# A change to a kernel

A Trainium2 kernel in Tile. Each change is traced through the code before it is run; then its result is given, and at the end why.

## The inputs

From the reference program:

~~~python
D_MODEL = 1024
BATCH = 1
SEQ = 1024
DEPTH = 2
N_MIXERS = 4
ROPE_THETA = 500000.0
Q_BLOCK = 128
LN_EPS = 1e-5
RMS_EPS = 1e-6
MAX_POS_OFFSET = 4096
DIFF_HEADS = 8
DIFF_HEAD_DIM = 64
FOX_HEADS = 16
FOX_HEAD_DIM = 64
MLA_HEADS = 16
MLA_NOPE = 64
MLA_ROPE = 32
MLA_V = 64
MLA_Q_RANK = 384
MLA_KV_RANK = 256
MOBA_HEADS = 16
MOBA_HEAD_DIM = 64
MOBA_BLOCK = 256
MOBA_TOPK = 3
MOBA_Q_CHUNK = 32
PARTIAL_ROT = 64 // 4
D_FF = 2816
CONV_WIDTH = 3
DEEPNORM_ALPHA = (2 * DEPTH) ** 0.25
DEEPNORM_BETA = (8 * DEPTH) ** -0.25
kernel_name = 'hybrid_interleaved_diff_fox_mla_moba_convffn'
~~~

The reference program's inputs, by name, type and shape:

~~~text
x: float32 [1, 1024, 1024]
positions: int32 [1, 1024]
diff_w_qkv: float32 [1, 1024, 3072]
diff_lambda_q1: float32 [1, 64]
diff_lambda_k1: float32 [1, 64]
diff_lambda_q2: float32 [1, 64]
diff_lambda_k2: float32 [1, 64]
diff_subln_g: float32 [1, 128]
diff_w_o: float32 [1, 1024, 1024]
fox_w_in: float32 [1, 1024, 3088]
fox_b_f: float32 [1, 16]
fox_w_o: float32 [1, 1024, 1024]
mla_w_down: float32 [0, 1024, 672]
mla_q_norm_g: float32 [0, 384]
mla_kv_norm_g: float32 [0, 256]
mla_w_uq: float32 [0, 384, 1536]
mla_w_ukv: float32 [0, 256, 2048]
mla_w_o: float32 [0, 1024, 1024]
moba_w_qkv: float32 [0, 1024, 3072]
moba_w_o: float32 [0, 1024, 1024]
ffn_w_in: float32 [2, 1024, 5632]
ffn_conv_w: float32 [2, 3, 2816]
ffn_conv_b: float32 [2, 2816]
ffn_w_out: float32 [2, 2816, 1024]
ln1_g: float32 [2, 1024]
ln1_b: float32 [2, 1024]
ln2_g: float32 [2, 1024]
ln2_b: float32 [2, 1024]
~~~

## The kernel

This version passes the check below. Parts that the changes do not touch are left out, as marked.

~~~python
import math
from contextlib import ExitStack
from functools import partial
import numpy as np
import concourse.bass as bass
from concourse import mybir
F32 = mybir.dt.float32
F32R = mybir.dt.float32r
BF16 = mybir.dt.bfloat16
I32 = mybir.dt.int32
AF = mybir.ActivationFunctionType
ALU = mybir.AluOpType
AX = mybir.AxisListType
PSUM = bass.MemoryType.PSUM
DRAM = bass.MemoryType.DRAM
P = 128
S = 1024
D = 1024
KT = D // P
NP = 8
FF = 2816
NF = FF // P
DH = 64
ALPHA = math.sqrt(2.0)
LN_EPS = 1e-5
RMS_EPS = 1e-6
LAM_INIT = 0.2
BIG = 3.0e38
ROPE_THETA = 500000.0
AHEAD = 6
EARLY = 8
D_EV, D_ROT, D_CUT, D_TV = 1, 9, 14, 1
LAG, VLAG, W_C = 1, 0, 2
FL = 1
TR = ((0, 1), (2, 3, 4), (5, 6, 7), ())
PIN = 1
D_MV = 2
WARM, EARLY0 = 11, 4
D_RD = 4
PSF, PSN, PN17 = (0,), 3, 0
PN1, PN2, PN3 = 256, 0, 256
PF = (0, 0, 0, 0)
S2, S3 = 1, 0
M7, G4 = 15, 8
ORDER = (0, 2, 1, 3)
T_ST, N_R, N_A = 2, 4, 6
X0_A, X0_B, X1 = 1, 2.5, 12
W_V, FRAC = 1, 0
POOL_SUMS = (1, 2, 5, 6, 7)
class Trunk:
    def __init__(self, ctx, tc, ins, out):
        self.tc, self.nc = tc, tc.nc
        self.i, self.out = ins, out
        pool = lambda **k: ctx.enter_context(tc.tile_pool(**k))
        self.cp = pool(name="const", bufs=1)
        self.xp = pool(name="act", bufs=16)
        self.wp = pool(name="wgt", bufs=3)
        self.qp = pool(name="qkv", bufs=7)
        self.tp = pool(name="tmp", bufs=4)
        self.pp = pool(name="prob", bufs=5)
        self.tt = pool(name="probT", bufs=3)
        self.lp = pool(name="bcast", bufs=2)
        self.sp = pool(name="small", bufs=8)
        self.ps = pool(name="psS", bufs=2, space=PSUM)
        self.pm = pool(name="psM", bufs=4, space=PSUM)
        self.dr = pool(name="scr", bufs=1, space=DRAM)
        self.nid = 0
    def nm(self, s):
        self.nid += 1
        return f"{s}_{self.nid}"
    def small(self, w=1, tag="sm", bufs=8):
        return self.sp.tile([P, w], F32, tag=f"{tag}{w}", name=self.nm(tag), bufs=bufs)
    def tmp(self, dt=F32, pool=None, tag="t", **k):
        return (pool or self.tp).tile([P, 1024], dt, tag=tag, name=self.nm(tag), **k)
    def split(self, hi, lo, src, scale=None):
        nc = self.nc
        nc.scalar.activation(hi, src, AF.Copy, scale=1.0 if scale is None else scale)
        if scale is None:
            nc.vector.tensor_tensor(lo, src, hi.bitcast(F32), op=ALU.subtract)
        else:
            nc.vector.scalar_tensor_tensor(
                lo, src, scale, hi.bitcast(F32), op0=ALU.mult, op1=ALU.subtract)
    def mm3(self, out, wh, wl, xh, xl, start, stop, onto=False):
        mm = partial(self.nc.tensor.matmul, skip_group_check=onto)
        mm(out, wh, xh, start=start, stop=False)
        mm(out, wh, xl, start=False, stop=False)
        mm(out, wl, xh, start=False, stop=stop)
    def weight(self, src):
        return self.cut(self.fetch(src))
    def fetch(self, src):
        st = self.wp.tile([P, 1024], F32, tag="wst", name=self.nm("wst"), bufs=2)
        self.nc.sync.dma_start(st, src)
        return st
    def cut(self, st, alt=None):
        if alt:
            wh, wl = alt
        else:
            wh = self.wp.tile([P, 1024], F32R, tag="wh", name=self.nm("wh"))
            wl = self.wp.tile([P, 1024], F32R, tag="wl", name=self.nm("wl"))
        self.split(wh, wl, st)
        return wh, wl
    def consts(self):
        nc, cp, i = self.nc, self.cp, self.i
        self.ident = cp.tile([P, P], F32, name="ident")
        nc.sync.dma_start(self.ident, i["ident"])
        mask = self.spare()[:, :P]
        nc.sync.dma_start(mask, i["mask"])
        self.mask = cp.tile([P, 1024], BF16, name="mask")
        nc.gpsimd.memset(self.mask[:, :1024 - P], 0.0)
        nc.vector.tensor_scalar(self.mask[:, 1024 - P:], mask, -1.0, None, op0=ALU.mult)
        self.qz = [[cp.tile([P, P], F32R, name=f"qz{h}{b}") for b in range(2)] for h in range(2)]
        for h in range(2):
            for t in self.qz[h]:
                nc.gpsimd.memset(t[64 - 64 * h:128 - 64 * h, :].bitcast(F32), 0.0)
        self.nz = [0, 0]
        self.ones = cp.tile([P, P], F32, name="ones")
        nc.vector.memset(self.ones, 1.0)
        self.cw, self.cb = [], []
        for l in range(2):
            cw = cp.tile([P, NF, 3], F32, name=f"cw{l}")
            cb = cp.tile([P, NF], F32, name=f"cb{l}")
            nc.sync.dma_start(cw, i["cw"][l])
            nc.sync.dma_start(cb, i["cb"][l])
            self.cw.append(cw)
            self.cb.append(cb)
        self.eps_rms = cp.tile([P, 1], F32, name="eps_rms")
        nc.vector.memset(self.eps_rms, RMS_EPS)
        self.eps_ln = cp.tile([P, 1], F32, name="eps_ln")
        nc.vector.memset(self.eps_ln, LN_EPS)
        self.gsub = cp.tile([P, 1], F32, name="gsub")
        nc.sync.dma_start(self.gsub, i["subln"])
        nc.vector.tensor_scalar(self.gsub, self.gsub, (1.0 - LAM_INIT) * -0.5 / P, None, op0=ALU.mult)
    def lam(self):
        nc = self.nc
        lv = self.spare()[:, :4 * DH].rearrange("p (a d) -> p a d", a=4)
        nc.sync.dma_start(lv, self.i["lam"].broadcast_to([P, 4, DH]))
        d = self.cp.tile([P, 2], F32, name="lamd")
        for j in range(2):
            nc.vector.tensor_tensor(lv[:, 2 * j], lv[:, 2 * j], lv[:, 2 * j + 1], op=ALU.mult)
            nc.vector.tensor_reduce(d[:, j:j + 1], lv[:, 2 * j], axis=AX.X, op=ALU.add)
        nc.scalar.activation(d, d, AF.Exp)
        self.nlam = self.cp.tile([P, 1], F32, name="nlam")
        nc.vector.tensor_tensor(self.nlam, d[:, 1:2], d[:, 0:1], op=ALU.subtract)
        nc.vector.tensor_scalar(self.nlam, self.nlam, -LAM_INIT, None, op0=ALU.add)
    def spare(self, dt=F32):
        return self.qp.tile([P, 1024], dt, tag="q1", name=self.nm("sp"))
    def rope_angles(self):
        nc, q = self.nc, self.nc.gpsimd
        rot = self.rot = self.cp.tile([P, 2], F32, name="rot")
        nc.scalar.dma_start(rot, self.i["rot"])
        pos = self.spare(I32)[:, :P]
        nc.scalar.dma_start(pos, self.i["pos"])
        a = self.spare()
        self.angles = [a[:, j * P:j * P + P] for j in range(4)]
        self.tab = a[:, 2 * P:4 * P]
        return pos
# ... lines 157 to 175 left out
    def rope_tables(self):
# ... lines 177 to 181 left out
        tab = self.lp.tile([P, 1024], F32, tag="lg", name="rope")
        turns = tab.rearrange("p (k s j) -> p s k j", s=2, j=P)
        self.cos, self.sin = turns[:, 0], turns[:, 1]
        dr = self.dr.tile([64, 1024], F32, name="rope")
# ... lines 186 to 193 left out
    def exp_table(self):
        nc = self.nc
        with self.tc.tile_critical():
            nc.scalar.preload_act_table_set("natural_log_exp_and_others")
            for t in self.angles[2:]:
                nc.scalar.copy(t[:, :1], t[:, :1])
    def xtile(self, which):
        return self.xp.tile([P, 512], F32R, tag=which, name=self.nm(which))
    def load_x(self, c, kts=range(0, KT, 2)):
        for kt in kts:
            st = self.tmp(pool=self.pp, tag="p")
            self.nc.sync.dma_start(
                st.rearrange("p (k n) -> p k n", k=2),
                self.i["xT"][:, kt:kt + 2, c * 512:c * 512 + 512])
            for j in range(2):
                h, l = self.xtile("xh"), self.xtile("xl")
                self.split(h, l, st[:, j * 512:j * 512 + 512])
                self.xh[kt + j, c], self.xl[kt + j, c] = h, l
    def dense_steps(self, ps, wh, wl, c, m=P):
        for kt in range(KT):
            self.mm3(ps, wh[:, kt * m:kt * m + m], wl[:, kt * m:kt * m + m],
                     self.xh[kt, c], self.xl[kt, c], kt == 0, kt == KT - 1)
            yield
    def dense(self, *a):
        for _ in self.dense_steps(*a):
            pass
    def mbank(self):
        return self.pm.tile([P, 512], F32, tag="m", name=self.nm("m"))
    def sbank(self):
        return self.ps.tile([P, 1024], F32, tag="s", name=self.nm("s"))
    def qtile(self, par):
        return self.qp.tile([P, 1024], F32R, tag=f"q{par}", name=self.nm("q"))
    def split_q(self, par, src, lo, scale, sl):
        x, y = par
        self.split(x[:, sl], lo, src, scale)
        return x[:, sl], y[:, sl], lo
    def move_q(self, x, y, lo, l):
        dma = lambda d, s: self.nc.sync.dma_start(d.bitcast(F32), s.bitcast(F32))
        if l == 0:
            dma(y[64:128], x[64:128])
            dma(x[64:128], lo[0:64])
            dma(y[0:64], lo[64:128])
        else:
            dma(y[0:64], x[64:128])
            dma(x[64:128], lo[0:64])
            dma(y[64:128], lo[64:128])
    def split_k(self, par, src, sl):
        a, b, lo = [t[:, sl] for t in par[:3]]
        self.split(a, lo, src)
        return (a, b, lo, par[3][:, sl] if len(par) > 3 else None)
    def move_k(self, a, b, lo, lo1):
        dma = lambda d, s: self.nc.sync.dma_start(d.bitcast(F32), s.bitcast(F32))
        dma(b[0:64], a[64:128])
        dma(b[64:128], a[64:128])
        dma(a[64:128], a[0:64])
        if lo1 is not None:
            dma(lo1[0:64], lo[64:128])
    def after(self, n, fn, *args):
        self.queue.append([n, partial(fn, *args)])
    def later(self, fn, *args):
        if self.fill is None:
            fn(*args)
        else:
            self.after(D_MV, fn, *args)
    def step(self):
        next(self.fill, None)
        self.pulse()
    def pulse(self):
        for e in self.queue:
            e[0] -= 1
        due = [e for e in self.queue if e[0] <= 0]
        self.queue = [e for e in self.queue if e[0] > 0]
        for e in due:
            e[1]()
    def ahead(self, i):
        if i < len(self.slabs):
            self.stage[i] = self.fetch(self.slabs[i])
    def ready(self, i):
        if i < len(self.slabs):
            self.w[i] = self.cut(self.stage.pop(i))
    def first_loads(self, pos):
        nc = self.nc
        st = [self.wp.tile([P, 1024], F32, tag="wst", name=self.nm("wst"), bufs=2) for _ in range(2)]
        for s in range(2):
            self.w[s] = [self.wp.tile([P, 1024], F32R, tag=t, name=self.nm(t)) for t in ("wh", "wl")]
# ... lines 279 to 289 left out
    def warm(self):
        nc = self.nc
        w = self.spare(BF16)[:, :512]
        nc.vector.memset(w, 0.0)
        ps = self.mbank()
        for _ in range(WARM):
            nc.tensor.matmul(ps, w[:, :P], w, start=True, stop=True)
# ... lines 297 to 379 left out
    def result(self, l, s, c, ps, dst, t):
        sl = slice(c * 512, c * 512 + 512)
        if dst is not None:
            self.nc.scalar.activation(dst[:, sl], ps, AF.Copy, scale=-DH ** -0.5 if s == 0 else 1.0)
        elif s == 0:
            lo = self.tp.tile([P, 512], F32R, tag="sq", name=self.nm("ql"), bufs=1)
            self.later(self.move_q, *self.split_q(t[:2], ps, lo, -DH ** -0.5, sl), l)
        else:
            self.later(self.move_k, *self.split_k((*t[2:5], t[7]), ps, sl))
    def halves(self, dst, t, c):
        sl = slice(c * 512, c * 512 + 512)
        q, k = dst[0][:, sl], dst[1][:, sl]
        self.later(self.move_q, *self.split_q(t[:2], q, q.bitcast(F32R), None, sl), 0)
        self.later(self.move_k, *self.split_k(t[2:5], k, sl))
    def gather(self, dst, r, c, other=None):
        if "t" not in r:
            r["t"] = self.tmp()
        t = r["t"][:, c * 512:c * 512 + 512]
        for j, x in enumerate(dst[:2]):
            q = other if other and j else self.nc.sync
            for h in range(2):
                rows = 64 * j + 32 * h
                n = slice(c * 512 + h * 256, c * 512 + h * 256 + 256)
                q.dma_start(t[rows:rows + 32, :256], x[48:80, n])
                for y in range(2):
                    q.dma_start(t[rows + y:rows + 32:2, 256:], x[49 - y:80:2, n])
    def turn(self, dst, r, c):
        nc = self.nc
        t = r["t"][:, c * 512:c * 512 + 512]
        r1, r2 = [x.rearrange("p (k j) -> p k j", j=P) for x in (t[:, :256], t[:, 256:])]
        cs = slice(2 * c, 2 * c + 2)
        nc.vector.tensor_tensor(r2, r2, self.sin[:, cs], op=ALU.mult)
        nc.vector.tensor_tensor(r1, r1, self.cos[:, cs], op=ALU.mult)
        nc.vector.tensor_tensor(r2, r2, r1, op=ALU.add)
        for j, x in enumerate(dst[:2]):
            for h in range(2):
                rows = 64 * j + 32 * h
                nc.sync.dma_start(x[48:80, c * 512 + h * 256:c * 512 + h * 256 + 256], t[rows:rows + 32, 256:])
    def turn_v(self, l, g, vf, va, vb, wait=False):
        tb = self.mbank()
        for j in range(4):
            self.nc.tensor.transpose(tb[:, j * P:j * P + P],
                                     vf[:, (4 * g + j) * P:(4 * g + j + 1) * P], self.ident)
        if wait:
            self.after(D_TV, self.cut_v, l, g, tb, va, vb)
        else:
            self.cut_v(l, g, tb, va, vb)
    def cut_v(self, l, g, tb, va, vb):
        if l == 0:
            self.split(va[:, g * 512:g * 512 + 512], vb[:, g * 512:g * 512 + 512], tb)
        else:
            t3 = tb.rearrange("p (k d) -> p k d", k=4)
            v3 = [t.rearrange("p (k d) -> p k d", k=8)[:, 4 * g:4 * g + 4] for t in (va, vb)]
            for h in range(2):
                self.split(v3[h][:, :, 64 * h:64 * h + 64],
                           v3[h][:, :, 64 - 64 * h:128 - 64 * h], t3[:, :, 64 * h:64 * h + 64])
    def scores(self, q, kd, kl, h, qt, l):
# ... lines 437 to 444 left out
        for c in range((ln + 511) // 512):
            ks = slice(c * 512, min(ln, c * 512 + 512))
            nc.tensor.matmul(sb[:, ks], q[:, qt * P:qt * P + P], kd[:, ks], start=True, stop=False)
            nc.tensor.matmul(sb[:, ks], qz[:m], kl[:m, ks], start=False, stop=True)
        return sb, ln
    def top(self, sb, ln):
        mn = self.small(tag="nm")
        self.nc.vector.tensor_tensor_reduce(sb[:, :ln], sb[:, :ln], self.mask[:, 1024 - ln:], 1.0, BIG,
                                            ALU.add, ALU.min, mn)
        return mn
    def groups(self, p):
        return ((0, 4), (4, 8)) if p < NP - 1 else ((0, 4), (4, 6), (6, 8))
    def diff_jobs(self, p, t):
        jobs = []
        for q0, q1 in self.groups(p):
            pts = []
            for qt in range(q0, q1):
                pr = {}
                jobs += [(qt, partial(self.diff_scores, p, t, qt, j, pr, pts)) for j in range(2)]
            jobs[-1] += (Values(self, 0, p, q0, q1, pts, t),)
        return jobs
    def ptile(self, l, p, h, qt):
        if l == 0:
            src = "tttp" "pppt" if p == NP - 1 else "hlpp" "pppp"
        elif p < NP - 1:
            src = ("hlpp" "pptp", "pthl" "pptp")[h]
        else:
            src = ("ttpp" "pptp", "ttpp" "tptp")[h]
        k = src[qt]
        if k in "hl":
            return self.tmp(pool=self.wp, tag="w" + k)
        return self.tmp() if k == "t" else self.tmp(pool=self.pp, tag="p")
    def diff_scores(self, p, t, qt, j, pr, pts):
# ... lines 478 to 480 left out
        yield
        pt = self.tmp(pool=self.wp, tag="wst", bufs=2) if j else self.ptile(0, p, 0, qt)
        nc.scalar.activation(pt[:, :ln], sb[:, :ln], AF.Exp, bias=mn, scale=-1.0, accum_out=lsum)
        yield
        rs = self.small(tag="rs")
        nc.vector.reciprocal(rs, lsum)
        if j == 0:
            nc.vector.tensor_scalar(pt[:, :ln], pt[:, :ln], rs, None, op0=ALU.mult)
            pr["p"] = pt
        else:
            p0 = pr["p"][:, :ln]
            nc.vector.tensor_tensor(rs, rs, self.nlam, op=ALU.mult)
            nc.vector.scalar_tensor_tensor(p0, pt[:, :ln], rs, p0, op0=ALU.mult, op1=ALU.add)
            pts.append(pr["p"])
        yield
    def of_tile(self, p):
        if p not in self.ofs:
            self.ofs[p] = self.otile()
        return self.ofs[p]
    def diff_values(self, of, ob, q0, q1):
        nc, w = self.nc, (q1 - q0) * P
        osl = of[:, q0 * P:q1 * P]
        nc.scalar.copy(osl, ob[:, :w])
        rd = self.tp.tile([P, 512], F32, tag="sq", name=self.nm("sq"), bufs=1)[:, :w]
        nc.scalar.activation(rd, osl, AF.Square)
        for _ in range(1 + FL):
            yield
        ms = self.mbank()[:, :w]
        nc.tensor.matmul(ms, self.ones, rd, start=True, stop=True)
        nc.scalar.activation(rd, ms, AF.Ln, scale=1.0 / P, bias=self.eps_rms)
        nc.scalar.activation(rd, rd, AF.Exp, scale=-0.5)
        nc.vector.scalar_tensor_tensor(ms, ms, P * RMS_EPS, rd, op0=ALU.add, op1=ALU.mult)
        nc.vector.scalar_tensor_tensor(osl, osl, self.gsub, rd, op0=ALU.mult, op1=ALU.mult)
        nc.vector.tensor_tensor(ms, ms, rd, op=ALU.mult)
        nc.vector.scalar_tensor_tensor(osl, ms, -3.0 * P, osl, op0=ALU.add, op1=ALU.mult)
    def otile(self):
        return self.tp.tile([P, 1024], F32, tag="of", name=self.nm("of"), bufs=1)
    def gate_logits(self, c):
        nc = self.nc
        if c == 0:
            st = self.tmp()[:, :P]
            nc.sync.dma_start(st, self.i["wf"])
            self.wf = [self.cp.tile([P, 128], F32R, name=f"wf{j}") for j in range(2)]
            self.split(*self.wf, st)
            self.bf = self.cp.tile([16, 1], F32, name="bf")
            nc.sync.dma_start(self.bf, self.i["bf"])
            self.z = self.tmp()
            self.zd = self.dr.tile([16, 1024], F32, name="zd")
            self.tri = self.cp.tile([P, P], F32, name="tri")
# ... lines 530 to 536 left out
    def forget_gates(self):
        nc = self.nc
        nc.sync.dma_start(self.zd, self.z[:16])
        w = self.tmp(pool=self.pp, tag="p")
        z, e, u, l, c = [w[:, j * P:j * P + P] for j in range(5)]
        nc.sync.dma_start(z, self.zd.rearrange("h (b t) -> (h b) t", t=P))
        nc.vector.scalar_tensor_tensor(u, z, -1.0, z, op0=ALU.mult, op1=ALU.max)
        nc.scalar.activation(e, u, AF.Exp, scale=-1.0)
        nc.vector.tensor_scalar(u, e, 2.0, None, op0=ALU.add)
        nc.vector.reciprocal(u, u)
        nc.vector.tensor_tensor(e, e, u, op=ALU.mult)
        nc.vector.tensor_tensor(u, e, e, op=ALU.mult)
        nc.vector.tensor_scalar(l, u, 1.0 / 17, None, op0=ALU.mult)
        for k in (15, 13, 11, 9, 7, 5, 3, 1):
            nc.vector.scalar_tensor_tensor(l, l, 1.0 / k, u if k > 1 else e, op0=ALU.add, op1=ALU.mult)
        nc.vector.tensor_scalar(z, z, 0.0, None, op0=ALU.min)
        nc.vector.scalar_tensor_tensor(l, l, -2.0, z, op0=ALU.mult, op1=ALU.add)
        nc.vector.tensor_tensor_scan(c, self.ones, l, 0.0, op0=ALU.mult, op1=ALU.add)
        self.c, self.cw8 = c, w
    def forget_sums(self):
        nc, c = self.nc, self.c
        tb = self.mbank()
        nc.tensor.matmul(tb[:, 0:1], self.tri, c[:, P - 1:P], start=True, stop=True)
        nc.vector.tensor_scalar(c, c, tb[:, 0:1], None, op0=ALU.add)
        self.cd = self.dr.tile([2, 16, 1024], F32, name="cd")
        w = self.cw8
        hl = [w[:, j * P:j * P + P].bitcast(F32R) for j in (5, 6)]
        self.split(*hl, c)
        for j in range(2):
            nc.sync.dma_start(self.cd[j].rearrange("h (b t) -> (h b) t", t=P), hl[j].bitcast(F32))
    def load_c(self, p, t):
        for h in range(2):
            self.nc.sync.dma_start(t[(4, 7)[h]][64:66, :].bitcast(F32), self.cd[:, 2 * p + h, :])
    def fox_jobs(self, p, t):
        jobs = []
        for q0, q1 in self.groups(p):
            for h in range(2):
                pts = []
                jobs += [(qt, partial(self.fox_scores, p, h, t, qt, pts)) for qt in range(q0, q1)]
                jobs[-1] += (Values(self, 1, p, q0, q1, pts, t, h),)
        return jobs
    def fox_scores(self, p, h, t, qt, pts):
# ... lines 579 to 581 left out
        yield
        pt = self.ptile(1, p, h, qt)
        nc.scalar.activation(pt[:, :ln], sb[:, :ln], AF.Exp, bias=mn, scale=-1.0, accum_out=lsum)
        yield
        rs = self.small(tag="rs")
        nc.vector.reciprocal(rs, lsum)
        nc.vector.tensor_scalar(pt[:, :ln], pt[:, :ln], rs, None, op0=ALU.mult)
        pts.append(pt)
        yield
    def fox_values(self, of, ob, q0, q1, h):
        r, w = 64 * h, (q1 - q0) * P
        osl = of[r:r + 64, q0 * P:q1 * P]
        self.nc.scalar.copy(osl, ob[64 - r:128 - r, :w])
        yield
        self.nc.vector.tensor_tensor(osl, ob[r:r + 64, :w], osl, op=ALU.add)
    def attention(self, l):
        nc = self.nc
        self.od = self.dr.tile([NP, P, 1024], F32, name=f"od{l}")
        tiles = lambda p: [self.qtile((p + l) % 2) for _ in range(7)] + (
            [self.lp.tile([P, 1024], F32R, tag="lg", name=self.nm("kl"))] if l else [])
        self.slabs = [self.i[f"w{l}"][s * NP + p] for p in range(NP) for s in range(3)]
        self.slabs += [self.i[f"wo{l}"][k] for k in range(8)]
        self.w, self.stage, self.queue = {}, {}, []
# ... lines 605 to 611 left out
        self.first_pair(l, cur) if l else self.first_pair_rotary(cur)
        live, values = [], []
        for p in range(NP):
            nxt = tiles(p + 1) if p < NP - 1 else None
            if nxt is not None:
                self.fill, n = self.project(l, p + 1, nxt), 48
            else:
# ... lines 619 to 628 left out
            def steps(goal):
                nonlocal done
                while done < min(goal - 0.5, n):
                    self.step()
                    done += 1
            for job in jobs:
                live, values = self.tick(live, values, job)
                w = job[0] + 1 + W_C - (W_V * self.coming(values) if l == 0 else 0)
                acc += w
                goal = base + (n - base) * acc / total
                steps(done + (goal - done) * FRAC)
                values = self.tock(values)
                steps(goal)
            while done < n:
# ... lines 643 to 646 left out
        self.fill, n = self.out_late(l), 12
        while live or values:
            live, values = self.tick(live, values, None)
            values = self.tock(values)
            for _ in range(min(n, T_ST)):
                self.step()
                n -= 1
        for _ in range(n):
            self.step()
        self.load_o(7, self.ofs[NP - 1])
        for _ in self.fill:
            self.pulse()
    def tick(self, live, values, job):
        ready = []
        if job is not None:
            g = job[1]()
            next(g)
            live = live + [[g, 0, job[2] if len(job) > 2 else None]]
        for v in values:
            v.products()
        for v in values:
            v.evacuate()
        keep = []
        for e in live:
            e[1] += 1
            if e[1] == 1 + LAG:
                next(e[0])
            elif e[1] == 2 + LAG:
                next(e[0])
            if e[1] == 2 + LAG + VLAG:
                if e[2] is not None:
                    ready.append(e[2])
            else:
                keep.append(e)
        return keep, values + ready
    def coming(self, values):
        n = sum(v.left() for v in values)
        return min(n, 1 if values and values[0].l == 0 else 2)
    def tock(self, values):
        n = 1 if values and values[0].l == 0 else 2
        for v in values:
            n -= v.turn(n)
        for v in values:
            v.finish()
        return [v for v in values if not v.over]
    def accumulate(self, acc, ps, alpha):
        if alpha is None:
            self.nc.vector.tensor_tensor(acc, ps, acc, op=ALU.add)
        else:
            self.nc.vector.scalar_tensor_tensor(acc, acc, alpha, ps, op0=ALU.mult, op1=ALU.add)
    def fetch_o(self, l, k):
        t = self.lp.tile([P, 1024], F32, tag="lg", name=self.nm("og")) if l == 0 and k < 2 else self.tmp()
        self.nc.sync.dma_start(t, self.od[k])
        self.og[k] = t
    def load_o(self, k, src=None, cs=(0, 1)):
        src = self.og[k] if src is None else src
        for c in cs:
            self.oh[k, c], self.ol[k, c] = self.xtile("xh"), self.xtile("xl")
            self.split(self.oh[k, c], self.ol[k, c], src[:, c * 512:c * 512 + 512])
    def o_lhs(self, k, tt):
        ts = slice(tt % 4 * P, tt % 4 * P + P)
        return self.oh[k, tt // 4][:, ts], self.ol[k, tt // 4][:, ts]
    def acc_tiles(self, l, src):
        acc = []
        for tt in range(8):
            a = self.qp.tile([P, 1024], F32, tag=f"q{self.own}", name=self.nm("acc")) if tt < 7 else \
                self.tmp(pool=self.pp, tag="p")
            self.nc.sync.dma_start(a, src[tt])
            acc.append(a)
        return acc
    def accumulate(self, tt, n, ps, alpha, norm=None):
        a = self.acc[tt][:, n * 512:n * 512 + 512]
        self.nc.vector.scalar_tensor_tensor(
            a, a, alpha, ps, op0=ALU.mult, op1=ALU.add,
            **({} if norm is None else {"accum_out": norm.sums[:, tt, n:n + 1]}))
    def out_mm(self, ps, k, tt, n, first, last):
        wh, wl = self.w[24 + k]
        ns = slice(n * 512, n * 512 + 512)
        self.mm3(ps, *self.o_lhs(k, tt), wh[:, ns], wl[:, ns], k == first, k == last)
    def out_ahead(self, l, c):
        if c == 0:
            self.oh, self.ol, self.og = {}, {}, {}
            self.fetch_o(l, 0)
            self.after(8, self.load_o, 0, None, (0,))
        else:
            self.ahead(25)
            self.after(3, self.load_o, 0, None, (1,))
            self.after(4, self.fetch_o, l, 1)
            self.after(6, self.ready, 25)
            self.after(8, self.load_o, 1)
# ... lines 737 to 761 left out
    def out_late(self, l):
# ... lines 763 to 768 left out
        def finished(tt, n, ps):
            self.after(1, self.accumulate, tt, n, ps, 1.0, norm)
            if n:
                st = []
                self.after(2, lambda: st.append(norm.stats(tt)))
                self.after(N_R, lambda: norm.root(st[0]))
                self.after(N_A, lambda: norm.apply(st[0], tt))
        for k in range(4, 7):
# ... lines 777 to 779 left out
            if k == 4:
                self.w[31] = self.cut(self.stage.pop(31), [
                    self.tt.tile([P, 1024], F32R, tag="pt", name=self.nm("wa")) for _ in range(2)])
        for (tt, n), ps in bank.items():
# ... lines 784 to 786 left out
        for tt in range(2, 8):
# ... lines 788 to 799 left out
        self.w.clear()
    def transposes(self, acc, c, kts=range(KT), pair=False):
        for kt in kts:
            tb = self.sbank()[:, :512] if pair else self.mbank()
            for j in range(4):
                self.nc.tensor.transpose(tb[:, j * P:j * P + P],
                                         acc[4 * c + j][:, kt * P:kt * P + P], self.ident)
            h, l = self.xtile("xh"), self.xtile("xl")
            self.split(h, l, tb)
            self.xh[kt, c], self.xl[kt, c] = h, l
    def turned(self, kt, c):
        tb = self.mbank()
        for j in range(4):
            self.nc.tensor.transpose(tb[:, j * P:j * P + P],
                                     self.acc[4 * c + j][:, kt * P:kt * P + P], self.ident)
        return tb
    def x_first(self, kt):
        tb = self.turned(kt, 0)
        if kt % 2 == 0:
            self.xf[kt] = self.tmp(pool=self.pp, tag="p")
        self.nc.scalar.copy(self.x_raw(kt), tb)
        self.x_split(1 + kt // 4, kt % 4, tb)
    def x_raw(self, kt):
        return self.xf[kt - kt % 2][:, kt % 2 * 512:kt % 2 * 512 + 512]
# ... lines 824 to 827 left out
        def t1(i):
            if i % 2 == 0:
                sums.append(self.tmp())
            sub(s1(i), self.turned(i, 1), self.x_raw(i))
            self.x_split(5, i, s1(i))
        def t2(i):
            tb = self.turned(i + 4, 1)
            sub(s1(i), tb, s1(i))
            self.x_split(3, i, tb)
        def t3(i):
            sub(self.x_raw(i), s1(i), self.x_raw(i))
            self.x_split(7, i, self.x_raw(i))
        def t4(i):
            sub(self.x_raw(i + 4), self.x_raw(i + 4), s1(i))
            self.x_split(4, i, self.x_raw(i + 4))
# ... lines 843 to 848 left out
    def x_split(self, m, i, src):
        if m in (1, 3, 5, 7):
            h, l = self.xtile("xh"), self.xtile("xl")
        else:
            par = self.own if m == 6 or (m == 4 and i < 3) else 1 - self.own
            hl = self.qtile(par)
            h, l = hl[:, :512], hl[:, 512:]
        self.split(h, l, src)
        self.x[m, i] = h, l
    def up_operand(self, g, u, m):
        lo, hi = slice(0, 512), slice(512, 1024)
        tt = self.nc.vector.tensor_tensor
# ... lines 861 to 870 left out
        hl = self.wp.tile([P, 1024], F32R, tag="wh" if self.flip else "wl", name=self.nm("wo"))
        self.split(hl[:, :512], hl[:, 512:], src)
        return hl
    def up_steps(self, l, acc):
# ... lines 875 to 882 left out
        def make(f, m):
            d = st.setdefault(f, {})
            if m == 1:
                d["wg"] = self.tmp(pool=self.tt, tag="pt") if f == 2 else \
                    self.wp.tile([P, 1024], F32, tag="wst", name=self.nm("wg"), bufs=2)
                nc.sync.dma_start(d["wg"], self.i["wi"][l, f])
            elif m == 5:
                d["wu"] = self.tmp()
                nc.sync.dma_start(d["wu"], self.i["wi"][l, NF + f])
            d[m, "w"] = self.up_operand(d["wg"], d.get("wu"), m)
# ... lines 893 to 910 left out
        def take(f, m):
# ... lines 912 to 914 left out
            if m == 1:
                d["g"] = self.qp.tile([P, 1024], F32, tag=f"q{1 - self.own}", name=self.nm("sg")) \
# ... lines 917 to 924 left out
        def takes(f, m):
            if f == 2 and m in (1, 2):
                return
            take(f, m)
            if (f, m) == (1, 4):
                take(2, 1)
            elif (f, m) == (2, 5):
                take(2, 2)
            if m == 4 and f > 1:
                self.gated(l, f, st.pop(f))
            elif f == 2 and m in (6, 3):
                self.gated(l, m == 3, st.pop(m == 3))
        return [([partial(make, *x)], partial(product, *x), partial(takes, *x)) for x in seq]
    def ffn(self, l):
        return Ffn(self, self.up_steps(l, self.acc), *self.down_steps(l))
# ... lines 940 to 958 left out
        last = f > NF - 3
        e = (self.tmp() if last else g)[:, :512]
        nc.vector.tensor_tensor(e, t[:, :512], t[:, 512:], op=ALU.add)
        def adds():
            for out, x in ((self.ad[k][:, 512:], t[:, 512:]), (self.sd["6"][k], t[:, 512:]), (self.sd["3"][k], e)):
                nc.gpsimd.dma_start(out, x, accum_op=ALU.add)
# ... lines 965 to 971 left out
    def down_steps(self, l):
        nc = self.nc
        H = NF // 2
# ... lines 975 to 981 left out
        last = {outs[m]: m for m in seq}
        at = {}
        def when(i, fn, *args):
            at.setdefault(i, []).append(partial(fn, *args))
# ... lines 986 to 988 left out
        def strip(name, dt=F32):
            nonlocal n_h
            n_h += 1
            return self.xp.tile([P, 512], dt, tag=("xl", "xh")[n_h % 2], name=self.nm(name))
        def load_a(m, k):
            a[m, k] = strip("ha")
            nc.sync.dma_start(a[m, k], self.sd[str(m)][k] if m in (3, 6, 7) else
                              self.ad[k + (0 if m in (1, 5) else H)][:, lo if m < 3 else hi])
        def load_b(n, k):
            def load(t, r):
                b[r, k] = t
                nc.sync.dma_start(t, w[(r // 10 - 1) * H + k][:, lo if r % 10 == 1 else hi])
            if n < 0 and k % 2 == 0:
                self.pair = self.wp.tile([P, 1024], F32, tag="wst", name=self.nm("wb"), bufs=2) if k % 4 else \
                    self.tmp(pool=self.tt, tag="pt")
            for r in ((11,), (12, 22), (22, 12), (21,), (21,))[n]:
                load(self.pair[:, k % 2 * 512:k % 2 * 512 + 512] if n < 0 else strip("wb"), r)
        def sub(dst, x, y):
            nc.vector.tensor_tensor(dst, x, y, op=ALU.subtract)
            return dst
        def minus(dst, x, y):
            nc.vector.scalar_tensor_tensor(dst, x, -1.0, y, op0=ALU.mult, op1=ALU.subtract)
            return dst
        def weights(m, k):
            if m == 5:
                return sub(b[12, k], b[11, k], b[12, k])
            if m == 6:
                return minus(b[11, k], b[12, k], b[22, k])
            if m == 7:
                return sub(b[12, k], b[22, k], b[12, k])
            if m == 4:
                return minus(b[21, k], b[21, k], b[11, k])
            return b[{1: 11, 2: 21, 3: 22}[m], k]
        ops = {}
        n_a = 0
        def make(m, k):
# ... lines 1025 to 1027 left out
            else:
                self.flip = not self.flip
                bt = self.wp.tile([P, 1024], F32R, tag="wh" if self.flip else "wl", name=self.nm("wo"))
                j = n_a % 6
                n_a += 1
                at = self.qtile(1 - self.own) if j == 0 else \
                    self.tp.tile([P, 1024], F32R, tag="of", name=self.nm("oa"), bufs=1) if j == 1 else \
                    self.pp.tile([P, 1024], F32R, tag="p", name=self.nm("oa"))
# ... lines 1036 to 1061 left out
        def drain(m, j):
            r, c = outs[m]
            t = acc[4 * r + j][:, c * 512:c * 512 + 512]
            nc.vector.scalar_tensor_tensor(
                t, t, ALPHA if first[r, c] == m else 1.0, banks[m][j], op0=ALU.mult, op1=ALU.subtract,
                **({"accum_out": self.norm2.sums[:, 4 * r + j, c:c + 1]} if last[r, c] == m else {}))
            if m == 4:
                st.append(self.norm2.stats(4 + j))
# ... lines 1070 to 1080 left out
        LEAD, G = 10, 2
        steps, start = [], 0
        for n, ms in enumerate(passes):
            g = G4 if n == 3 else G
            groups = [(k,) for k in range(H - g)] + [tuple(range(H - g, H))]
            for ks in groups:
                for j, m in enumerate(ms):
                    mk = [(m, k) for k in ks] if n in (0, 3) else \
                        [(x, k) for k in ks for x in ms[::-1]] if j == 0 else []
                    steps.append(([partial(make, *x) for x in mk], partial(product, m, ks),
                                  partial(drain, m, 3) if ks[-1] == H - 1 and m != 4 else None))
            for k in range(H):
                i = start + (min(len(ms) * k, len(ms) * len(groups) - 1) - LEAD if n < 3 else k - 10)
                for m in ms:
                    when(i, load_a, m, k)
                when(i, load_b, n, k)
# ... lines 1097 to 1099 left out
        def load_acc(tt):
            acc.append(self.qp.tile([P, 1024], F32, tag=f"q{self.own}", name=self.nm("acc")) if tt < 7 else
                       self.tmp(pool=self.pp, tag="p"))
            self.acc = acc
        def half(tt, c):
            cs = slice(c * 512, c * 512 + 512)
            nc.sync.dma_start(acc[tt][:, cs], self.hs[tt][:, cs])
        for tt in range(8):
# ... lines 1108 to 1110 left out
        def norm():
            self.norm2 = Norm(self, acc, "ln2", l)
# ... lines 1113 to 1117 left out
        for tt in range(4):
# ... lines 1119 to 1122 left out
    def run(self):
        dram = lambda n, k: self.dr.tile([k, P, 1024], F32, name=n)
        self.hd, self.hs = dram("hd", 8), dram("hs", 8)
        self.ad = [self.dr.tile([P, 1024], F32, name=f"ad{f}") for f in range(NF)]
        self.sd = {r: [self.dr.tile([P, 512], F32, name=f"sd{r}{k}") for k in range(NF // 2)] for r in "673"}
        self.resid = self.i["x"].rearrange("(t p) d -> t p d", p=P)
        for l in range(2):
            self.own = (NP + l) % 2
            self.attention(l)
            self.ff.run()
            self.resid = self.hd
class Values:
    def __init__(self, k, l, p, q0, q1, pts, t, h=0):
        self.k, self.l, self.p, self.pts, self.h = k, l, p, pts, h
        self.q0, self.q1, self.per = q0, q1, 4 // (q1 - q0)
        self.last = q1 == 8 and h == l
        self.v = t[5 + h:6 + h] if l else t[5:7]
        self.kp, self.tb, self.hl, self.ob, self.end, self.over = 0, [], [], None, None, False
    def left(self):
        return -((self.kp - self.q1) // self.per)
    def turn(self, n):
        m = 0
        while m < n and self.kp < self.q1:
            self.turn_one()
            m += 1
        return m
    def turn_one(self):
        k, nc = self.k, self.k.nc
        tb, w, parts = k.mbank(), 0, []
        for kt in range(self.kp, self.kp + self.per):
            first = max(self.q0, kt)
            parts.append((kt, w, (first - self.q0) * P))
            for q in range(first, self.q1):
                nc.tensor.transpose(tb[:, w:w + P], self.pts[q - self.q0][:, kt * P:kt * P + P], k.ident)
                w += P
        self.tb.append((tb, w, parts))
        self.kp += self.per
    def evacuate(self):
        k = self.k
        for tb, w, parts in self.tb:
            hl = k.tt.tile([P, 1024], F32R, tag="pt", name=k.nm("pt"))
            k.split(hl[:, :w], hl[:, 512:512 + w], tb[:, :w])
            self.hl.append((hl, parts))
        self.tb = []
    def products(self):
        k, mm, width = self.k, self.k.nc.tensor.matmul, (self.q1 - self.q0) * P
        if self.hl and self.ob is None:
            self.ob = k.mbank()
        for hl, parts in self.hl:
            for kt, col, q in parts:
                n = width - q
                o, vs = self.ob[:, q:width], slice(kt * P, kt * P + P)
                h, l = hl[:, col:col + n], hl[:, 512 + col:512 + col + n]
                first, last = kt == 0, kt == self.q1 - 1
                if self.l == 0:
                    k.mm3(o, self.v[0][:, vs], self.v[1][:, vs], h, l, first, last)
                else:
                    mm(o, self.v[0][:, vs], h, start=first, stop=False)
                    mm(o, self.v[0][:, vs], l, start=False, stop=last)
                if last:
                    a = k.of_tile(self.p), self.ob, self.q0, self.q1
                    self.end = k.diff_values(*a) if self.l == 0 else k.fox_values(*a, self.h)
                    self.ob = None
        self.hl = []
    def finish(self):
        if self.end is not None and next(self.end, True):
            self.over = True
            if self.last and self.p < NP - 1:
                self.k.nc.sync.dma_start(self.k.od[self.p], self.k.ofs.pop(self.p))
class Ffn:
    def __init__(self, k, up, down, at):
        self.k, self.steps, self.at, self.up = k, up + down, at, len(up)
        self.makes, self.first, self.made = [], [], 0
        for mk, _, _ in self.steps:
            self.first.append(len(self.makes))
            self.makes += mk
    def make(self, n):
        while self.made < min(len(self.makes), n):
            self.made += 1
            self.makes[self.made - 1]()
    def run(self):
        self.k.x_second()
        last = None
        for i, (_, run, after) in enumerate(self.steps):
            for fn in self.at.get(i - self.up, ()):
# ... lines 1208 to 1212 left out
            run()
            if last is not None:
                last()
            last = after
        if last is not None:
            last()
class Norm:
    def __init__(self, k, acc, which, l):
        self.k, self.acc, self.which, self.l = k, acc, which, l
        nc = k.nc
        self.sums = k.sp.tile([P, 8, 2], F32, tag="sums", name=k.nm("sums"), bufs=2)
        self.g, self.b = [k.lp.tile([P, 1024], F32, tag="lg", name=k.nm("lg")) for _ in range(2)]
        nc.sync.dma_start(self.g, k.i[f"{which}_g"][l:l + 1].broadcast_to([P, 1024]))
        nc.sync.dma_start(self.b, k.i[f"{which}_b"][l:l + 1].broadcast_to([P, 1024]))
        nc.scalar.activation(self.g, self.g, AF.Copy, scale=-0.5)
        self.final = which == "ln2" and l == 1
    def norm(self, tt):
        st = self.stats(tt)
        self.root(st)
        self.apply(st, tt)
    def tiles(self, t0, n=1):
        k = self.k
        return (t0, [k.small(tag="nm") for _ in range(n)],
                *[k.small(n, f"n{j}", 4 if n == 1 else 1) for j in range(3)])
    def stats(self, tt, st=None):
        k, nc = self.k, self.k.nc
        st = self.tiles(tt) if st is None else st
        j = tt - st[0]
        nm, v = st[1][j], st[2][:, j:j + 1]
        nc.vector.tensor_scalar(nm, self.sums[:, tt, 0:1], self.sums[:, tt, 1:2], -1.0 / D,
                                op0=ALU.add, op1=ALU.mult)
        junk = k.tp.tile([P, 1024], BF16, tag="sq", name=k.nm("junk"), bufs=1)
        nc.scalar.activation(junk, self.acc[tt], AF.Square, bias=nm, accum_out=v)
        return st
    def root(self, st):
        nc, (_, _, v, y, t) = self.k.nc, st
        nc.scalar.activation(y, v, AF.Ln, scale=1.0 / D, bias=self.k.eps_ln)
        nc.scalar.activation(y, y, AF.Exp, scale=-0.5)
        nc.vector.tensor_scalar(v, v, 1.0 / D, LN_EPS, op0=ALU.mult, op1=ALU.add)
        if v.shape[1] == 1:
            nc.vector.scalar_tensor_tensor(t, y, v, y, op0=ALU.mult, op1=ALU.mult)
        else:
            nc.vector.tensor_tensor(t, y, y, op=ALU.mult)
            nc.vector.tensor_tensor(t, t, v, op=ALU.mult)
        nc.vector.scalar_tensor_tensor(y, t, -3.0, y, op0=ALU.add, op1=ALU.mult)
    def apply(self, st, tt):
# ... lines 1259 to 1262 left out
        nm, y, t = st[1][tt - st[0]], st[3][:, j], st[4][:, j]
        n = (PN1 if tt < 7 else PN17) if self.which == "ln1" else PN2 if tt < 4 else PF[tt - 4] if self.final else PN3
        h0, h1 = slice(0, n), slice(n, 1024)
        if n:
            nc.vector.tensor_tensor(t, nm, y, op=ALU.mult)
            nc.scalar.activation(a[:, h0], a[:, h0], AF.Identity, scale=y, bias=t)
            nc.gpsimd.tensor_tensor(a[:, h0], a[:, h0], self.g[:, h0], op=ALU.mult)
        u = k.tmp(pool=k.tt, tag="pt") if self.final and tt > 3 else a
        nc.vector.scalar_tensor_tensor(u[:, h1], a[:, h1], nm, self.g[:, h1], op0=ALU.add, op1=ALU.mult)
        if n:
            nc.gpsimd.tensor_tensor(a[:, h0], a[:, h0], self.b[:, h0], op=ALU.add)
        parts = (slice(0, 512), slice(512, 1024)) if self.final and tt == 7 else (h1,)
        for ns in parts:
            nc.vector.scalar_tensor_tensor(a[:, ns], u[:, ns], y, self.b[:, ns], op0=ALU.mult, op1=ALU.add)
            if self.final:
                nc.sync.dma_start(dst[:, ns], a[:, ns])
        if not self.final or n:
            ns = h0 if self.final else slice(0, 1024)
            nc.sync.dma_start(dst[:, ns], a[:, ns])
def _layout(inputs):
# ... lines 1283 to 1285 left out
    pair = np.concatenate([head[0], 64 + head[1]])
    cols = (np.arange(NP)[:, None] * P + pair[None, :]).reshape(-1)
    def slabs(w):
        k, n = w.shape
        return np.ascontiguousarray(
            w.reshape(KT, P, n // P, P).transpose(2, 1, 0, 3).reshape(n // P, P, KT * P))
# ... lines 1292 to 1326 left out
def kernel(**inputs):
# ... lines 1328 to 1332 left out
    aps = {k: nc.dram_tensor(f"in_{k}", v.shape, mybir.dt.from_np(v.dtype), kind="ExternalInput").ap()
           for k, v in arrays.items()}
    out = nc.dram_tensor("out", (S, D), F32, kind="ExternalOutput").ap()
# ... lines 1336 to 1341 left out
~~~

## The check

Each version is built for the chip and then run in the instruction-level simulator with its race detector on. The run must end, and the outputs must be finite and agree with the reference within bounds. A version can fail by a data race, a semaphore race, a deadlock, NaN or inf, wrong values, a read of memory that it has not written, or a refusal by the build. The simulator fills memory that was never written with NaN and refuses most reads of bytes that still belong to an earlier tile. Tile gives a tile its slot at its first write; tiles of one tag take their slots in the order in which the code first writes them, while other ready work may be reordered; a deadlock over slots is found when the kernel is built.

## Change 1, to the kernel above

~~~diff
--- before.py
+++ after.py
@@ -113,8 +113,8 @@
             for t in self.qz[h]:
                 nc.gpsimd.memset(t[64 - 64 * h:128 - 64 * h, :].bitcast(F32), 0.0)
         self.nz = [0, 0]
-        self.ones = cp.tile([P, P], F32, name="ones")
-        nc.vector.memset(self.ones, 1.0)
+        self.ones = cp.tile([P, P], F32R, name="ones")
+        nc.vector.memset(self.ones.bitcast(F32), 1.0)
         self.cw, self.cb = [], []
         for l in range(2):
             cw = cp.tile([P, NF, 3], F32, name=f"cw{l}")
@@ -497,21 +497,33 @@
         if p not in self.ofs:
             self.ofs[p] = self.otile()
         return self.ofs[p]
-    def diff_values(self, of, ob, q0, q1):
+    def diff_values(self, of, ob, q0, q1, p):
         nc, w = self.nc, (q1 - q0) * P
         osl = of[:, q0 * P:q1 * P]
         nc.scalar.copy(osl, ob[:, :w])
-        rd = self.tp.tile([P, 512], F32, tag="sq", name=self.nm("sq"), bufs=1)[:, :w]
-        nc.scalar.activation(rd, osl, AF.Square)
+        last = p + q0 // 4 >= NP - 1
+        if last:
+            sq = self.tt.tile([P, 1024], F32, tag="pt", name=self.nm("sq"))
+        else:
+            hl, sq = [self.lp.tile([P, 1024], d, tag="lg", name=self.nm("sq")) for d in (F32R, F32)]
+            h, l = hl[:, :w], hl[:, 512:512 + w]
+        rd, sq = sq[:, :w], sq[:, 512:512 + w]
+        nc.scalar.activation(sq, osl, AF.Square)
+        if not last:
+            self.split(h, l, sq)
         for _ in range(1 + FL):
             yield
         ms = self.mbank()[:, :w]
-        nc.tensor.matmul(ms, self.ones, rd, start=True, stop=True)
+        if last:
+            nc.tensor.matmul(ms, self.ones.bitcast(F32), sq, start=True, stop=True)
+        else:
+            nc.tensor.matmul(ms, self.ones, h, start=True, stop=False)
+            nc.tensor.matmul(ms, self.ones, l, start=False, stop=True)
         nc.scalar.activation(rd, ms, AF.Ln, scale=1.0 / P, bias=self.eps_rms)
         nc.scalar.activation(rd, rd, AF.Exp, scale=-0.5)
-        nc.vector.scalar_tensor_tensor(ms, ms, P * RMS_EPS, rd, op0=ALU.add, op1=ALU.mult)
+        nc.scalar.activation(sq, rd, AF.Square)
         nc.vector.scalar_tensor_tensor(osl, osl, self.gsub, rd, op0=ALU.mult, op1=ALU.mult)
-        nc.vector.tensor_tensor(ms, ms, rd, op=ALU.mult)
+        nc.vector.scalar_tensor_tensor(ms, ms, P * RMS_EPS, sq, op0=ALU.add, op1=ALU.mult)
         nc.vector.scalar_tensor_tensor(osl, ms, -3.0 * P, osl, op0=ALU.add, op1=ALU.mult)
     def otile(self):
         return self.tp.tile([P, 1024], F32, tag="of", name=self.nm("of"), bufs=1)
@@ -551,7 +563,7 @@
             nc.vector.scalar_tensor_tensor(l, l, 1.0 / k, u if k > 1 else e, op0=ALU.add, op1=ALU.mult)
         nc.vector.tensor_scalar(z, z, 0.0, None, op0=ALU.min)
         nc.vector.scalar_tensor_tensor(l, l, -2.0, z, op0=ALU.mult, op1=ALU.add)
-        nc.vector.tensor_tensor_scan(c, self.ones, l, 0.0, op0=ALU.mult, op1=ALU.add)
+        nc.vector.tensor_tensor_scan(c, self.ones.bitcast(F32), l, 0.0, op0=ALU.mult, op1=ALU.add)
         self.c, self.cw8 = c, w
     def forget_sums(self):
         nc, c = self.nc, self.c
@@ -665,7 +677,8 @@
         for v in values:
             v.products()
         for v in values:
-            v.evacuate()
+            if v.l == 0:
+                v.evacuate()
         keep = []
         for e in live:
             e[1] += 1
@@ -686,6 +699,9 @@
         n = 1 if values and values[0].l == 0 else 2
         for v in values:
             n -= v.turn(n)
+        for v in values:
+            if v.l:
+                v.evacuate()
         for v in values:
             v.finish()
         return [v for v in values if not v.over]
@@ -1181,7 +1197,7 @@
                     mm(o, self.v[0][:, vs], l, start=False, stop=last)
                 if last:
                     a = k.of_tile(self.p), self.ob, self.q0, self.q1
-                    self.end = k.diff_values(*a) if self.l == 0 else k.fox_values(*a, self.h)
+                    self.end = k.diff_values(*a, self.p) if self.l == 0 else k.fox_values(*a, self.h)
                     self.ob = None
         self.hl = []
     def finish(self):
~~~

### Trace

1. The hunks in order.
 - `consts`: `self.ones` [128,128] becomes F32R; its memset goes through `bitcast(F32)`.
 - `diff_values`: takes `p`. The old `rd` tile (pool `tp`, tag `sq`, bufs=1) goes. For `last`, one `pt` tile (pool `tt`, bufs=3) is used; otherwise two `lg` tiles (pool `lp`, bufs=2): `hl` (F32R) and `sq` (F32). The matmul is split into two F32R products, and a ScalarE square of `rd` replaces one VectorE product.
 - `forget_gates`: the scan reads `self.ones.bitcast(F32)`.
 - `tick`/`tock`: for l=1, `evacuate` moves from `tick` to `tock`, after `turn`.
 - `Values.products`: passes `self.p` to `diff_values`.

2. `ones`. The memset writes 1.0 as F32 bits into a 4-byte dtype, just as `qz` is filled with `t[...].bitcast(F32)`, an F32R tile that the score matmuls then read. The sum needs only the value 1.0. Readers of `self.ones` in printed code are the scan (now bitcast), the last-case matmul (bitcast) and the split-case matmuls (F32R with F32R `h`, `l`). The dtypes pair up in each case.

3. Arithmetic in `diff_values`. Before: ms = (ms + P·eps)·rd, later ·rd. After: `sq` = rd², ms = (ms + P·eps)·sq. These are the same up to rounding. `rd` is columns 0..w-1 and `sq` is columns 512..512+w-1 with w ≤ 512, so the halves are disjoint and stay within 1024. The second Square overwrites `sq` after the matmul or split has read it, an order Tile tracks. The VectorE instruction has `ms` in PSUM as its only PSUM tensor input, and `sq` is in SBUF. The `h + l` split sums to the F32 square. Values hold.

4. The value of `last`: `p + q0 // 4 >= NP - 1`, with NP = 8. Pair 0, groups (0,4) and (4,8): 0 and 1, not last. Pair 6: q0=0 gives 6, not last; q0=4 gives 7, last. Pair 7: always last. So thirteen of the sixteen-plus groups in layer 0 take two `lg` tiles, beginning with pair 0's first group.

5. Who else holds `lg` slots in layer 0? `self.lp = pool(name="bcast", bufs=2)` gives tag `lg` two slots. In `rope_tables`: `tab = self.lp.tile([P, 1024], F32, tag="lg", name="rope")`, then `self.cos, self.sin = turns[:, 0], turns[:, 1]`. So `cos` and `sin` are views of an `lg` tile, not copies in the const pool. They are read by `turn`: `nc.vector.tensor_tensor(r2, r2, self.sin[:, cs], op=ALU.mult)` and the `cos` line. The callers in `project` and `first_pair_rotary` are left out. But `turn` takes `dst` and `c` and works on rows 48:80 of one pair's q and k, so each pair's heads need it; pairs 1 to 7 are projected by `self.fill, n = self.project(l, p + 1, nxt), 48` during pairs 0 to 6. The rope slot therefore stays occupied until pair 7's turn, in pair 6's fill. Lines 186 to 193 are unseen, but no printed line moves `cos` or `sin` elsewhere.

6. By hand, pair 0 group (0,4), l=0. Slot A: rope. Slot B: free. `diff_values` writes in this order:
 - `nc.scalar.activation(sq, osl, AF.Square)`: the first write of `sq`; it takes slot B.
 - `self.split(h, l, sq)`: the first write of `hl`; it needs a third slot.
 
 Can B be released? Its later accessors are the Ln, Exp, Square and VectorE lines; the Ln reads `ms`, which is written by `nc.tensor.matmul(ms, self.ones, h, ...)`, which reads `hl`. So B waits on `hl`, and `hl` waits on a slot. B cannot free itself.

7. Could A be released early by reordering, with pair 1 to 7's turns executed ahead of `hl`? Take the projection of the later pairs. It accumulates into PSUM; `mbank` is tag `m`, with 4 slots. The printed consumers of layer 0 results (`turn_v`, `turn_one`, `products`) also draw `m` banks. `ms = self.mbank()` is itself an `m` tile whose first write is the matmul that reads `hl`. First writes in one tag keep code order, so no `m` tile written later in the code can start. Also `of` has bufs=1: `otile` for pair 1 waits for pair 0's store to `od[0]`, which waits for the final VectorE line of both groups. Pair 1's `ob` then cannot be copied to `osl` and its bank stays held. Pair 3's q tiles (tag parity, 7 slots) need pair 1's to be freed, and pair 1's `v` tiles are read by its products. The turns of the last pairs thus lie behind pair 0's `diff_values`.

8. The cycle: `hl` first write → rope's release → pair 7's turn → later projections and pair 1's values → pair 0's `of` and `ms` → matmul on `hl`. Nothing outside the ring opens it. The old code avoided it: `rd` used tag `sq` in pool `tp`, and the printed layer-0 attention use of the second `lg` slot is `fetch_o` for `k < 2`, late in the layer. The `last` guard covers those late fetches but not the rope table.

9. `fetch_o` with `lg` and the last groups: those use `pt` instead. During layer 0, `evacuate` makes at most one `pt` tile per tock's `turn(1)` and `sq` holds one more over two yields; three slots suffice there. `out_late` also takes two `pt` tiles (`wa`) for slab 31; its surroundings are partly left out, so that meeting stays unjudged and comes later than step 6 anyway.

10. `tick`/`tock` for l=1. Before: tock t makes `tb`; tick t+1 runs `products` then `evacuate`; tick t+2 multiplies. After: tock t makes `tb` and evacuates it; tick t+1 multiplies. `turn(2)` makes at most two `tb`, hence two `pt` tiles, both read by the next tick's `products`, which then sets `self.hl = []`. Three slots are enough and `self.tb` is emptied each time. `Values.last` and `finish` are unaffected: `self.end` is still set in `products` before `finish` runs. For l=0 the order is as before.

11. `forget_gates`: the scan reads [128,128] ones as F32 against `l` of [128,128]; shapes match.

12. Weighing: the arithmetic, dtypes and layer 1 ordering close. The `lg` tag needs three live tiles (rope, `sq`, `hl`) with two slots, from the first `diff_values` call onward, on every order that keeps the first-write rule. The only uncertainty is the unseen body of `project` and lines 186 to 193. The forecast is a slot deadlock, found at build.

Verdict before the run: it deadlocks (chance of passing: 6 in 100).

### Result

The version deadlocked.

~~~text
DeadlockException: Deadlock detected!
Tile sq_187_1038 (needed by I-1041, InstActivation from kernel.py::77) is waiting for a slot of tag 'lg' of pool 'bcast' (bufs=2); all of that tag's slots are held by rope_262, sq_188_1039.
Tile p_264_1329 (needed by I-1330, InstActivation from kernel.py::483) is waiting for a slot of tag 'p' of pool 'prob' (bufs=5); all of that tag's slots are held by p_143_827, p_160_901, p_176_990, p_194_1082, p_248_1264.
Tile s_266_1341 (needed by I-1342, InstMatmult from kernel.py::447) is waiting for a slot of tag 's' of pool 'psS' (bufs=2); all of that tag's slots are held by s_252_1282, s_259_1313.
Tile wh_300_1506 (needed by I-1508, InstActivation from kernel.py::77) is waiting for a slot of tag 'wh' of pool 'wgt' (bufs=3); all of that tag's slots are held by wh_177_998, wh_216_1143, wh_226_1181.
If the tiles on a line above must be live at the same time, raise bufs= for their tag or give some of them another tag.
  line 1352, in kernel: with tile.TileContext(nc) as tc:
~~~

## Why change 1 failed

Another version passed the same check. Against the failing version:

~~~diff
--- before.py
+++ after.py
@@ -501,24 +501,23 @@
         nc, w = self.nc, (q1 - q0) * P
         osl = of[:, q0 * P:q1 * P]
         nc.scalar.copy(osl, ob[:, :w])
-        last = p + q0 // 4 >= NP - 1
-        if last:
-            sq = self.tt.tile([P, 1024], F32, tag="pt", name=self.nm("sq"))
-        else:
-            hl, sq = [self.lp.tile([P, 1024], d, tag="lg", name=self.nm("sq")) for d in (F32R, F32)]
+        sq = self.tp.tile([P, 512], F32, tag="sq", name=self.nm("sq"), bufs=1)[:, :w]
+        nc.scalar.activation(sq, osl, AF.Square)
+        last = p == NP - 1
+        if not last:
+            hl = self.lp.tile([P, 1024], F32R, tag="lg", name=self.nm("hl"))
             h, l = hl[:, :w], hl[:, 512:512 + w]
-        rd, sq = sq[:, :w], sq[:, 512:512 + w]
-        nc.scalar.activation(sq, osl, AF.Square)
-        if not last:
             self.split(h, l, sq)
         for _ in range(1 + FL):
             yield
         ms = self.mbank()[:, :w]
         if last:
             nc.tensor.matmul(ms, self.ones.bitcast(F32), sq, start=True, stop=True)
+            rd = self.tt.tile([P, 1024], F32, tag="pt", name=self.nm("rd"))[:, :w]
         else:
             nc.tensor.matmul(ms, self.ones, h, start=True, stop=False)
             nc.tensor.matmul(ms, self.ones, l, start=False, stop=True)
+            rd = self.lp.tile([P, 1024], F32, tag="lg", name=self.nm("rd"))[:, :w]
         nc.scalar.activation(rd, ms, AF.Ln, scale=1.0 / P, bias=self.eps_rms)
         nc.scalar.activation(rd, rd, AF.Exp, scale=-0.5)
         nc.scalar.activation(sq, rd, AF.Square)
~~~

In a non-last group, `diff_values` takes two `lg` tiles: `hl, sq = [self.lp.tile([P, 1024], d, tag="lg", ...) for d in (F32R, F32)]`. Tag `lg` of pool `bcast` has `bufs=2`, and `rope_tables` already holds one slot, since `self.cos, self.sin` are views of its `tab`. The Square into `sq` is the first write and takes the other slot. `self.split(h, l, sq)` then makes the first write of `hl`, a third live tile. `sq`'s slot is freed only after the later Ln, Exp and Square, and Ln reads `ms`, whose matmul reads `hl`. So `sq` waits on `hl` and `hl` waits on a slot. The message shows it: `sq_187_1038` (number 187, created just before 188, so `hl`) waits while `rope_262` and `sq_188_1039` hold both slots. The `p`, `s` and `wh` lines are likely knock-on waits.

The repair cures it. The square goes to tag `sq`, so only `hl` needs `lg`. `rd` asks for `lg` only after the matmuls have read `h` and `l`, so `hl` can free its slot first. Within `diff_values`, peak demand is rope plus one tile. The old kernel was protected because `rd` used tag `sq` of pool `tp`.

The rule that decides it, a slot taken at first write, is stated under "The check"; the message shows which tiles still held the slots.

On a chip. The build stops while the instructions are being ordered, so no program exists and nothing reaches a chip.

The trace in hindsight. The forecast was right. Step 6 decided it: B's release waits on Ln, Ln on the matmul, the matmul on `hl`. The message confirms rope and `sq` as the holders. Step 9's "`evacuate` makes at most one `pt` tile per tock's `turn(1)`" holds: `tock` shares `n = 1` among all the values of layer 0, and the next `tick` evacuates what that turn made. Step 7's and 8's ring through pair 7's turn rested on the left-out `project` and `rope_tables`; the result settles only that rope still held its slot when ordering stopped. Step 4's "thirteen of the sixteen-plus groups" recounts to seven pairs of two groups, 14, less pair 6's second, 13, out of 17; it stands.

To carry over. When scratch moves into a shared tag, count the tiles live at once, long-lived table views included, in first-write order; a tile whose release depends on the next tile of the same tag needs a slot of its own.
